# A change to a kernel

A Trainium2 kernel in raw Bass. Each change is traced through the code before it is run; then its result is given, and at the end why.

## The inputs

From the reference program:

~~~python
D_MODEL = 1024
BATCH = 1
SEQ = 512
DEPTH = 1
HEAD_DIM = 64
ROPE_DIM = HEAD_DIM // 4
ROPE_THETA = 500000.0
NORM_EPS = 1e-6
D_FF = 2816
NSA_HEADS = 8
NSA_KV_GROUPS = 2
NSA_HPG = NSA_HEADS // NSA_KV_GROUPS
CMP_BLOCK = 32
CMP_STRIDE = 16
CMP_HIDDEN = 2 * HEAD_DIM
SLC_BLOCK = 64
SLC_TOPN = 16
WIN = 512
Q_BLOCK = 128
FORCE = 1e9
DIL_PAIRS = ((128, 1), (512, 4), (2048, 16))
DIL_GROUPS = len(DIL_PAIRS)
DIL_HEADS = 4
DIL_BLOCK = 128
NSA_Q = NSA_HEADS * HEAD_DIM
NSA_KV = NSA_KV_GROUPS * HEAD_DIM
DIL_W = DIL_HEADS * HEAD_DIM
IN_SIZES = (NSA_Q, 6 * NSA_KV, 3 * NSA_HEADS, 3 * DIL_GROUPS * DIL_W, 2 * D_MODEL)
N_IN = sum(IN_SIZES)
NEG = -1e30
kernel_name = "hybrid_nsa_dilated_macaron_block"
_drawn_inputs = setup_inputs
def setup_inputs(seed: int = 0) -> dict:
    key = jax.random.key(seed)
    ks = jax.random.split(key, 20)
    f32 = jnp.float32
    def w(k, shape, fan_in):
        return jax.random.normal(k, shape, f32) * fan_in ** -0.5
    def gain(k, shape):
        return 1.0 + 0.02 * jax.random.normal(k, shape, f32)
    x = jax.random.normal(ks[0], (BATCH, SEQ, D_MODEL), f32)
    offset = jax.random.randint(ks[1], (BATCH, 1), 0, 4096, dtype=jnp.int32)
    positions = (offset + jnp.arange(SEQ, dtype=jnp.int32)[None, :]).astype(jnp.int32)
    return {
        "x": x,
        "positions": positions,
        "norm_ffn1": gain(ks[2], (DEPTH, D_MODEL)),
        "ffn1_w_in": w(ks[3], (DEPTH, D_MODEL, 2 * D_FF), D_MODEL),
        "ffn1_w_out": w(ks[4], (DEPTH, D_FF, D_MODEL), D_FF),
        "norm_mix": gain(ks[5], (DEPTH, D_MODEL)),
        "w_in": w(ks[6], (DEPTH, D_MODEL, N_IN), D_MODEL),
        "cmp_pos": 0.02 * jax.random.normal(ks[7], (DEPTH, 2, CMP_BLOCK, HEAD_DIM), f32),
        "cmp_w1": w(ks[8], (DEPTH, 2, CMP_BLOCK * HEAD_DIM, CMP_HIDDEN), CMP_BLOCK * HEAD_DIM),
        "cmp_w2": w(ks[9], (DEPTH, 2, CMP_HIDDEN, HEAD_DIM), CMP_HIDDEN),
        "w_branch_nsa": w(ks[10], (DEPTH, NSA_Q, D_MODEL), NSA_Q),
        "w_branch_dil": w(ks[11], (DEPTH, DIL_W, D_MODEL), DIL_W),
        "w_out": w(ks[12], (DEPTH, D_MODEL, D_MODEL), D_MODEL),
        "norm_ffn2": gain(ks[13], (DEPTH, D_MODEL)),
        "ffn2_w_in": w(ks[14], (DEPTH, D_MODEL, 2 * D_FF), D_MODEL),
        "ffn2_w_out": w(ks[15], (DEPTH, D_FF, D_MODEL), D_FF),
        "norm_final": gain(ks[16], (D_MODEL,)),
    }
def setup_inputs(seed=0):
    import zlib
    import numpy as np
    out = dict(_drawn_inputs(seed))
    spreads = {}
    factors = {'norm_ffn1': 6.455,
     'norm_mix': 8.0,
     'cmp_pos': 37.616,
     'norm_ffn2': 18.692,
     'norm_final': 8.163}
    for name, (base, spread) in spreads.items():
        noise = np.random.default_rng([zlib.crc32(name.encode()), seed]).standard_normal(out[name].shape)
        drawn = base * np.exp(spread * noise) if base else spread * noise
        out[name] = __import__('jax').numpy.asarray(drawn.astype(out[name].dtype))
    for name, factor in factors.items():
        out[name] = (out[name] * factor).astype(out[name].dtype)
    return out
~~~

## The kernel

This version passes the check below. Parts that the changes do not touch are left out, as marked.

~~~python
from contextlib import ExitStack
import numpy as np
import concourse.bass as bass
from concourse import mybir
ALU = mybir.AluOpType
ACT = mybir.ActivationFunctionType
AX = mybir.AxisListType
F32 = mybir.dt.float32
F32R = mybir.dt.float32r
BF16 = mybir.dt.bfloat16
I32 = mybir.dt.int32
P = 128
T = 512
D = 1024
FF = 2816
TT = T // P
KD = D // P
FT = FF // P
HALF = FT // 2
DH = 64
HPG = 4
NCMP = 31
NC = 32
KCOL = 512
GCOL = KCOL + 6 * P
DCOL = GCOL + 24
DW = 3 * 256
MCOL = DCOL + 3 * DW
SCALE = DH ** -0.5
EPS = 1e-6
BIG = 2.0 ** 100
THETA = 500000.0
TWO_PI = (6.28125, 0.0019350051879882812, 3.0199159819e-07)
MAGIC = 12582912.0
CLS = 4
BAND = T + CLS - 1
SLOT = 16 * P
NG = 24
VCOL = 2 * P + NG
# ... lines 40 to 61 left out
def build(nc, x, positions, norm_ffn1, ffn1_w_in, ffn1_w_out, norm_mix, w_in, cmp_pos, cmp_w1, cmp_w2,
# ... lines 63 to 65 left out
    with outer:
        def sem(name):
            return outer.enter_context(nc.semaphore(name))
        def sb(name, shape, dt=F32, scope=outer):
            return scope.enter_context(nc.sbuf_tensor(name, shape, dt))
        xT = sb("xT", [P, KD, T])
        xg_hi = sb("xg_hi", [P, KD, T], F32R)
        xg_lo = sb("xg_lo", [P, KD, T], F32R)
        w_raw = sb("w_raw", [P, 2, KD * VCOL])
        w_hi = sb("w_hi", [P, 2, KD * VCOL], F32R)
        w_lo = sb("w_lo", [P, 2, KD * VCOL], F32R)
        rstd_row = sb("rstd_row", [P, T])
        rstd_col = sb("rstd_col", [P, TT + CLS])
        cos_t = sb("cos_t", [P, T])
        sin_t = sb("sin_t", [P, T])
        sumsq = sb("sumsq", [P, T])
        square = sb("square", [P, 2, T])
        tmp_a = sb("tmp_a", [P, T])
        tmp_b = sb("tmp_b", [P, T])
        const = sb("const", [P, 2 * P + 4])
        vec_rows = sb("vec_rows", [64, P])
        vec_cols = sb("vec_cols", [P, 64])
        warm = sb("warm", [P, 1])
        norm_s = sb("norm_s", [P, 4, TT + CLS])
        gains = vec_cols[:, 0:32].rearrange("p (n m) -> p n m", n=4)
        pos_t = vec_cols[:, 32:64].rearrange("p (v j) -> p v j", v=2)
        ident = const[:, 0:P]
        ones = const[:, P:2 * P]
        freq = const[:, 2 * P:2 * P + 1]
        with ExitStack() as scope:
# ... lines 96 to 104 left out
            v_dil = sb("v_dil", [P, TT, 3, 256], F32, scope)
# ... lines 106 to 109 left out
            gates = sb("gates", [P, TT, 24], F32, scope)
            stat = sb("stat", [P, 2, 4, 4], F32, scope)
            mask = sb("mask", [P, 4 * P + BAND], BF16, scope)
            w2 = sb("w2", [P, 2, DH], F32, scope)
            hid = sb("hid", [DH, 2, P], F32, scope)
            hid_t = sb("hid_t", [P, 2, DH], F32, scope)
        with ExitStack() as scope:
            slots = [sb(f"slot_{i}", [P, T], F32R, scope) for i in range(28)]
        y_parts = [(slots[10 + c], slots[i]) for c, i in enumerate((3, 7, 8, 9, 16, 17))]
        merged = [(slots[18 + m], slots[i]) for m, i in enumerate((0, 1, 2, 4, 5, 6, 26, 27))]
        y_scope.close()
        cmp_w1_tiles = [probs[:, :, :].rearrange("p a c -> p (a c)").rearrange("p (j h) -> p j h", h=P),
                        v_dil[:, :, :, :].rearrange("p a b c -> p (a b c)")[:, 0:SLOT].rearrange("p (j h) -> p j h", h=P)]
        ident_b = mask[:, 0:P]
        causal_b = mask[:, P:2 * P]
        class_b = mask[:, 2 * P:3 * P]
        band_b = mask[:, 4 * P:4 * P + BAND]
        cmp_b = mask[:, 3 * P:4 * P]
        def of_class(t, r):
            return t.rearrange("p (i r) -> p r i", r=CLS)[:, r, :]
        ps = outer.enter_context(nc.psum_tensor("ps", [P, 8, T], F32))
        def ktiles(w):
            return w.rearrange("(k p) c -> p k c", p=P)
        win = ktiles(w_in[0])
        MU = []
        def columns(cols, c):
            MU.append((c * len(cols) * KD, [((i * KD * c, KD, c), win[:, :, at:at + c])
                                            for i, at in enumerate(cols)], True))
            return len(MU) - 1
        U_CTOK = columns([KCOL, KCOL + P], P)
        U_K = columns([KCOL + 2 * P, KCOL + 4 * P], P)
        MU.append((KD * VCOL, [((0, KD, VCOL), win[:, :, at:at + c], 0, to)
                               for at, c, to in ((KCOL + 3 * P, P, 0), (KCOL + 5 * P, P, P), (GCOL, NG, 2 * P))], True))
        U_V = len(MU) - 1
        U_Q = []
# ... lines 145 to 149 left out
        U_VD = [columns([DCOL + 2 * DW + g * 256, DCOL + 2 * DW + g * 256 + P], P) for g in range(3)]
        U_QK = [[columns([DCOL + g * 256 + hp * P, DCOL + DW + g * 256 + hp * P], P) for g in range(3)]
# ... lines 152 to 154 left out
        U_GM, U_BR = {}, {}
        def gate_unit(m):
            if m < KD:
                U_GM[m] = columns([MCOL + m * P, MCOL + D + m * P], P)
        gate_unit(0)
        gate_unit(1)
        for mm in range(KD // 2):
# ... lines 162 to 168 left out
        U_WO = []
        for mm in range(KD // 2):
# ... lines 171 to 173 left out
        FU = FT + 2 * KD
        MIX0 = FU
        FFN2 = MIX0 + len(MU)
        N_UNITS = FFN2 + FU
# ... lines 178 to 205 left out
        std_ready = sem("std_ready")
        diag_ready = sem("rstd_diagonal_ready")
        row_psum = sem("rstd_row_in_psum")
        row_ready = sem("rstd_row_ready")
# ... lines 210 to 215 left out
        proj_psum = sem("projection_in_psum")
        proj_read = sem("projection_read")
        swap_landed = sem("rope_pairs_swapped")
        sin_ready = sem("rope_sin_part_ready")
        cos_ready = sem("rope_cos_part_ready")
        rope_done = sem("rope_done")
        padded = sem("padding_cleared")
        tok_ready = sem("cmp_tokens_ready")
        hid_ready = sem("cmp_hidden_ready")
        hidt_psum = sem("cmp_hidden_t_in_psum")
        hidt_ready = sem("cmp_hidden_t_ready")
        cmp_psum = sem("cmp_kv_in_psum")
        cmp_ready = sem("cmp_kv_ready")
# ... lines 229 to 254 left out
        ITEMS = []
# ... lines 256 to 259 left out
        N_NSA = len(ITEMS)
# ... lines 261 to 263 left out
        def ends_pair(n):
            if n < N_NSA:
                return n // 10 if n % 10 == 9 else None
            return 4 + (n - N_NSA) // 8 if (n - N_NSA) % 8 == 7 else None
        Q_ROPE, Q_RAW, KS, KW = 0, 4, 8, 9
        QD = [10, 0]
        KDS = [13, 4]
        CH = [("t", U_CTOK, 0, "tok0"), ("t", U_CTOK, 1, "tok1"), ("t", U_K, 0, "ks"), ("t", U_K, 1, "kw")]
# ... lines 272 to 283 left out
        roped_slot = {n: (Q_ROPE + int(n[1]) if n[0] == "q" and len(n) == 2 else s)
                      for n, s in slot_of.items() if not n.startswith("tok")}
        ROPED = [c for c, ch in enumerate(CH) if ch[3] in roped_slot]
        last_chunk = {}
        for c, ch in enumerate(CH):
            last_chunk[ch[1]] = c
        def final_view(tt):
            return w_raw[:, tt // 2, (tt % 2) * D:(tt % 2) * D + D]
        def tile_of(t, m):
            return t[:, bass.ds(m, 1), :].rearrange("p a t -> p (a t)")
        def before_in_slot(j):
            return j - 2
# ... lines 296 to 310 left out
        def width_of(j):
            if MIX0 <= j < FFN2:
                return MU[j - MIX0][0]
            return SLOT if j - (FFN2 if j >= FFN2 else 0) < FT else HALF * P
        def ends_unit(c):
            return last_chunk[CH[c][1]] == c
        def chunks(a, b):
            return [("chunk", c) for c in range(a, b)]
        N_PRE = N_CH1 + 1
        C_V, C_Q = 4, 8
        STEPS = [("first_chunks",), ("chunk", 2, (0, KD // 2)), ("rstd",), ("chunk", 2, (KD // 2, KD)),
# ... lines 322 to 325 left out
        def pieces_of(c):
            k = KD // 2 if CH[c][0] == "n" else KD // 4
            return [(c, at, at + k) for at in range(0, KD, k)]
        PIECES = [piece for c in range(N_PRE, len(CH)) for piece in pieces_of(c)]
        N_QKV = sum(c < N_CH3 for c, _, _ in PIECES)
        QKV_STEPS, LAST_STEP = N_NSA + 2, len(ITEMS) - 2
# ... lines 332 to 341 left out
        def filled(n):
            c, part = FILL.get(n, (0, (0, 0)))
            return c if part[1] == KD else None
        def fill_of(c):
            return [n for n, (cc, _) in FILL.items() if cc == c]
        assert done == len(PIECES) and max(fill_of(N_CH2 - 1)) < N_NSA - 2 and max(fill_of(N_CH3 - 1)) < N_NSA + 5 \
            and max(FILL) < len(ITEMS) - 1
        assert max(fill_of(N_CH2)) >= 18 and max(fill_of(N_CH3 - 2)) >= 28
        def by_class(name):
            return name in ("vd1", "vd2")
        def bank_of(c):
            return c % 4 if c < N_PRE else 7
        def wo_bank(m):
            return m % 2 + (4 if m >= 4 else 0)
        def splits_y(n):
            return n - N_NSA - 9 if 0 <= n - N_NSA - 9 < 5 else None
        def merge_banks(m):
            return ((7, 2), 0) if m % 2 == 0 else ((6, 3), 4)
        def gate_args(m):
            return (tmp_a[:, :], tmp_b[:, :]) if m % 2 == 0 else (square[:, 0, :], square[:, 1, :])
        block = outer.enter_context(nc.Block())
        def load(sp, j, s, pieces):
            for piece in pieces:
                (at, k, c), src = piece[0], piece[1]
                p0 = piece[2] if len(piece) > 2 else 0
                rows = src.shape[0]
                dst = w_raw[p0:p0 + rows, s, at:at + k * c].rearrange("p (k c) -> p k c", k=k)
                if len(piece) > 3:
                    dst = dst[:, :, piece[3]:piece[3] + src.shape[2]]
                sp.dma_start(dst, src).then_inc(landed[s], 16)
        def sync_ffn(sp, base, wi, wd, before=None):
            wi, wd = ktiles(wi[0]), ktiles(wd[0])
            k0 = base
            def up(i, s, wait):
                f = 2 * i + s
                if wait:
                    sp.wait_ge(lo_ready, k0 + f - 1)
                load(sp, None, (base + s) % 2,
                     [((0, KD, P), wi[:, :, bass.ds(f * P, P)]), ((KD * P, KD, P), wi[:, :, bass.ds(f * P + FF, P)])])
# ... lines 381 to 394 left out
        def _(sp):
            xv = x[0].rearrange("(t p) d -> p t d", p=P)
            def x_half(h):
                cols = slice(h * D // 2, (h + 1) * D // 2)
                for tt in range(TT):
                    sp.dma_start(x_nat[:, tt, cols], xv[:, tt, cols]).then_inc(x_landed[h], 16)
            sync_ffn(sp, 0, ffn1_w_in, ffn1_w_out, x_half)
            for u, (_, pieces, _) in enumerate(MU):
                j = MIX0 + u
                sp.wait_ge(lo_ready, j - 1)
                load(sp, j, j % 2, pieces)
                if u == U_Q[0]:
                    sp.wait_ge(proj_read, 2)
                    for kv in range(2):
                        for par in range(2):
                            for g in range(2):
                                sp.dma_start(pool[par * DH:par * DH + DH, 12 + 2 * kv + g, 0:T - par],
                                             pool[g * DH:g * DH + DH, 10 + kv, par:T]).then_inc(tokens_landed, 16)
            sync_ffn(sp, FFN2, ffn2_w_in, ffn2_w_out)
            ov = out[0].rearrange("(t p) d -> p t d", p=P)
            for tt in range(TT):
                sp.wait_ge(fin_act, tt + 1)
                sp.wait_ge(fin_dve, tt + 1)
                sp.dma_start(ov[:, tt, :], final_view(tt)).then_inc(out_landed, 16)
            sp.wait_ge(out_landed, 16 * TT)
        def pool_squares(pe, n):
            for m in range(KD if n < 3 else KD - 1):
                v = KD * n + m
                pe.wait_ge(sq_ready, v + 1)
                if m == 0:
                    if n:
                        pe.wait_ge(col_psum, n)
                    nc.gpsimd.tensor_copy(sumsq[:, :], square[:, m % 2, :]).then_inc(acc_done, 1)
                else:
                    pe.wait_ge(acc_done, v)
                    nc.gpsimd.tensor_tensor(sumsq[:, :], sumsq[:, :], square[:, m % 2, :], ALU.add).then_inc(acc_done, 1)
        def pool_rope(pl, c):
            r = ROPED.index(c)
            x = pool[:, slot_of[CH[c][3]], :]
            pl.wait_ge(proj_read, c + 1)
            if r:
                pl.wait_ge(rope_done, r)
            for at in (0, DH):
                for i, j in ((0, 8), (8, 0)):
                    pl.dma_start(tmp_a[at + i:at + i + 8, :], x[at + j:at + j + 8, :]).then_inc(swap_landed, 16)
            nc.gpsimd.tensor_tensor(tmp_b[:, :], x, cos_t[:, :], ALU.mult).then_inc(cos_ready, 1)
            pl.wait_ge(swap_landed, 64 * (r + 1))
            nc.gpsimd.tensor_tensor(tmp_a[:, :], tmp_a[:, :], sin_t[:, :], ALU.mult).then_inc(sin_ready, 1)
            pl.wait_ge(cos_ready, r + 1)
            pl.wait_ge(sin_ready, r + 1)
            nc.gpsimd.tensor_tensor(pool[:, roped_slot[CH[c][3]], :], tmp_a[:, :], tmp_b[:, :], ALU.add).then_inc(rope_done, 1)
        @block.gpsimd
        def _(pl):
            pl.dma_start(cos_t[:, :].bitcast(I32), positions.broadcast_to([P, T])).then_inc(pos_landed, 16)
            pool_squares(pl, 0)
            pool_squares(pl, 1)
            pl.wait_ge(ffn_sems[0]["unit_done"], FU)
            pl.dma_start(mask[:, :], masks).then_inc(small_landed, 16)
            for kv, dst in enumerate(cmp_w1_tiles):
                pl.dma_start(dst, cmp_w1[0, kv].rearrange("(j q) h -> q j h", q=P)).then_inc(w1_landed, 16)
            pl.dma_start(w2[:, :, :], cmp_w2[0].rearrange("v h d -> h v d")).then_inc(small_landed, 16)
            nc.gpsimd.memset(k_cmp[:, :], 0.0)
            nc.gpsimd.memset(probs_t[:, :, :], 0.0).then_inc(padded, 1)
            for c in range(len(CH)):
                if c in ROPED:
                    pool_rope(pl, c)
            pool_squares(pl, 2)
            pool_squares(pl, 3)
        def act_split(act, j, it=0):
            s, k = j % 2, j
            if j >= N_UNITS:
                return
            act.wait_ge(landed[s], landed_at[j] + 32 * it)
            if k >= 2:
                done, value = release(before_in_slot(j))
                act.wait_ge(done, value + 2 * it)
            w = width_of(j)
            nc.scalar.activation(w_hi[:, s, 0:w], w_raw[:, s, 0:w], ACT.Copy).then_inc(hi_ready, 1)
        def act_first_hi(act, m):
            act.wait_ge(xt_psum, m + 1)
            nc.scalar.activation(xg_hi[:, m, :], ps[:, m, :], ACT.Copy, scale=gains[:, 0, m:m + 1]).then_inc(g_hi, 1)
        def act_square(act, m):
            act.wait_ge(x_new, m + 1)
            if m >= 2:
                act.wait_ge(acc_done, m - 1)
            nc.scalar.activation(square[:, m % 2, :], xT[:, m, :], ACT.Square).then_inc(sq_ready, 1)
        def act_gain(act, n, m0, it=0):
            m, v = m0 + it, KD * n + m0 + it
            act.wait_ge(x_new, v + 1)
            if KD * n + m0 >= 2:
                act.wait_ge(acc_done, v - 1)
            if n < 3:
                nc.scalar.activation(tile_of(xg_hi, m), tile_of(xT, m), ACT.Copy,
                                     scale=gains[:, n, bass.ds(m, 1)]).then_inc(g_hi, 1)
            nc.scalar.activation(square[:, m0 % 2, :], tile_of(xT, m), ACT.Square).then_inc(sq_ready, 1)
            if n == 3:
                nc.scalar.activation(tile_of(xT, m), tile_of(xT, m), ACT.Copy,
                                     scale=gains[:, n, bass.ds(m, 1)]).then_inc(z_ready, 1)
        def act_std(act, n):
            act.wait_ge(var_ready, n + 1)
            w = TT + CLS if n == 1 else TT
            nc.scalar.activation(norm_s[:, 1, 0:w], norm_s[:, 0, 0:w], ACT.Sqrt).then_inc(std_ready, 1)
        def act_ffn(act, i, base, norm):
            S = ffn_sems[i]
            def evac(f):
                act.wait_ge(S["gate_scaled"], f + 1)
                nc.scalar.activation(tmp_a[:, :], tmp_a[:, :], ACT.Silu).then_inc(S["silu_ready"], 1)
                act.wait_ge(S["prod_ready"], f + 1)
                nc.scalar.activation(tile_of(p_hi, f), tmp_b[:, :], ACT.Copy).then_inc(S["prod_hi"], 1)
            act_std(act, norm)
            act_split(act, base + 2)
            act_split(act, base + 3)
            evac(0)
            evac(1)
            with act.Fori(1, FT // 2 - 1) as it:
                for s in range(2):
                    act_split(act, base + s + 2, it)
                    evac(2 * it + s)
            for s in range(2):
                act_split(act, base + FT + s)
                evac(FT - 2 + s)
                if i == 0 and s:
                    act.wait_ge(rope_args, 1)
                    nc.scalar.activation(sin_t[:, :], sin_t[:, :], ACT.Sin, scale=0.5).then_inc(rope_sines, 1)
                    nc.scalar.activation(cos_t[:, :], cos_t[:, :], ACT.Sin).then_inc(rope_sines, 1)
            with act.Fori(0, KD // 2 - 1) as it:
                for ml in range(2):
                    act_split(act, base + FT + 2 * ml + 2, 2 * it)
                    act_split(act, base + FT + 2 * ml + 3, 2 * it)
                    act_gain(act, norm + 1, ml, 2 * it)
            for ml in range(2):
                for h in range(2):
                    act_split(act, base + FU - 2 + 2 * ml + h)
                act_gain(act, norm + 1, KD - 2 + ml)
                if ml == 0:
                    nc.scalar.activation(warm[:, :], ones[:, 0:1], ACT.Sqrt)
# ... lines 531 to 545 left out
        def act_copy_probs(act, n):
            it, e = ITEMS[n], n % 2
            act.wait_ge(trans_psum, n + 1)
            if n >= 2:
                act.wait_ge(pv_psum, n - 1)
            if it[0] == "cmp":
                nc.scalar.activation(probs_t[0:NC, e, 0:256], ps[0:NC, 4, 0:256], ACT.Copy).then_inc(pt_act, 1)
            else:
                nk = (it[3] + 1) * P if it[0] == "nsa" else T
                nc.scalar.activation(probs_t[:, e, 0:nk], ps[:, 4, 0:nk], ACT.Copy).then_inc(pt_act, 1)
        def act_y(act, n):
            act.wait_ge(pv_psum, n + 1)
            src, dst = ps[:, 6, :], y[:, ends_pair(n), :]
            if n >= N_NSA:
                src, dst = src.rearrange("p (r i) -> p r i", r=CLS), dst.rearrange("p (i r) -> p r i", r=CLS)
            nc.scalar.activation(dst, src, ACT.Copy).then_inc(y_read, 1)
        def act_sigmoid(act, m):
            if m >= 2:
                act.wait_ge(gm_scaled, m - 1)
            for i in range(2):
                last = nc.scalar.activation(gate_args(m)[i], gate_args(m)[i], ACT.Sigmoid)
            last.then_inc(sig_ready, 1)
        def act_split_y(act, c):
            act.wait_ge(y_read, c + 1)
            act.wait_ge(scores_psum, N_NSA + 8)
            nc.scalar.activation(y_parts[c][0][:, :], y[:, c, :], ACT.Copy).then_inc(y_hi_ready, 1)
# ... lines 572 to 588 left out
        def _(act):
# ... lines 590 to 643 left out
            for tt in range(TT):
                if tt == 0:
                    act_std(act, 3)
                act.wait_ge(fin_psum, tt + 1)
                act.wait_ge(row_ready, 4)
                nc.scalar.activation(final_view(tt)[:, 0:T], ps[:, 2 * tt, :], ACT.Copy,
                                     scale=rstd_col[:, tt:tt + 1]).then_inc(fin_act, 1)
        chain = [0]
        def link(dve, ins):
            chain[0] += 1
            ins.then_inc(dve_chain, 1)
            dve.wait_ge(dve_chain, chain[0])
        V = nc.vector
        def dve_split(dve, j, it=0, half=None):
            s, k = j % 2, j
            if j >= N_UNITS:
                return
            w = width_of(j)
            c = slice(0, w) if half is None else slice(half * w // 2, (half + 1) * w // 2)
            dve.wait_ge(hi_ready, k + 1 + 2 * it)
            lo = V.tensor_tensor(w_lo[:, s, c], w_raw[:, s, c], w_hi[:, s, c].bitcast(F32), ALU.subtract)
            if half != 0:
                lo.then_inc(lo_ready, 1)
        def dve_gain(dve, n, m0, it=0):
            m, v = m0 + it, KD * n + m0 + it
            if n < 3:
                dve.wait_ge(g_hi, v + 1)
                V.scalar_tensor_tensor(out=tile_of(xg_lo, m), in0=tile_of(xT, m), scalar=gains[:, n, bass.ds(m, 1)],
                                       in1=tile_of(xg_hi, m).bitcast(F32), op0=ALU.mult,
                                       op1=ALU.subtract).then_inc(g_lo, 1)
        def dve_rstd(dve, n):
            w = TT + CLS if n == 1 else TT
            var, std, inv, t = (norm_s[:, i, 0:w] for i in range(4))
            dve.wait_ge(col_psum, n + 1)
            V.tensor_scalar(var, ps[:, 7, 0:2 * w].rearrange("p (t two) -> p t two", two=2)[:, :, 0],
                            1.0 / D, EPS, ALU.mult, ALU.add).then_inc(var_ready, 1)
            dve.wait_ge(std_ready, n + 1)
            link(dve, V.reciprocal(inv, std))
            link(dve, V.tensor_tensor(t, inv, inv, ALU.mult))
            link(dve, V.tensor_tensor(t, t, var, ALU.mult))
            link(dve, V.tensor_scalar(t, t, -0.5, 1.5, ALU.mult, ALU.add))
            if n == 3:
                V.tensor_tensor(rstd_col[:, 0:w], inv, t, ALU.mult).then_inc(row_ready, 1)
                return
            link(dve, V.tensor_tensor(rstd_col[:, 0:w], inv, t, ALU.mult))
            for tt in range(TT):
                last = V.tensor_scalar(tmp_a[:, tt * P:tt * P + P], ident, rstd_col[:, tt:tt + 1], None, ALU.mult)
            last.then_inc(diag_ready, 1)
        def dve_row(dve, n):
            dve.wait_ge(row_psum, n + 1)
            V.tensor_copy(rstd_row[:, :], ps[:, 6, :]).then_inc(row_ready, 1)
            dve.wait_ge(row_ready, n + 1)
        def dve_ffn(dve, i, base, norm):
            S = ffn_sems[i]
            def evac(f, s):
                dve.wait_ge(S["unit_done"], f + 1)
                V.tensor_tensor(tmp_a[:, :], ps[:, 2 * s, :], rstd_row[:, :], ALU.mult).then_inc(S["gate_scaled"], 1)
                if not (isinstance(f, int) and f == 0):
                    dve.wait_ge(S["prod_lo"], f)
                V.tensor_tensor(tmp_b[:, :], ps[:, 2 * s + 1, :], rstd_row[:, :], ALU.mult).then_inc(S["value_scaled"], 1)
                dve.wait_ge(S["silu_ready"], f + 1)
                dve.wait_ge(S["value_scaled"], f + 1)
                V.tensor_tensor(tmp_b[:, :], tmp_a[:, :], tmp_b[:, :], ALU.mult).then_inc(S["prod_ready"], 1)
                dve.wait_ge(S["prod_hi"], f + 1)
                V.tensor_tensor(tile_of(p_lo, f), tmp_b[:, :], tile_of(p_hi, f).bitcast(F32),
                                ALU.subtract).then_inc(S["prod_lo"], 1)
            def residual(m0, it=0):
                v = KD * (norm + 1) + m0 + it
                dve.wait_ge(S["unit_done"], FT + 2 * (m0 + it + 1))
                V.scalar_tensor_tensor(out=tile_of(xT, m0 + it), in0=ps[:, 4 + m0 % 2, :], scalar=0.5,
                                       in1=tile_of(xT, m0 + it), op0=ALU.mult, op1=ALU.add).then_inc(x_new, 1)
                dve_gain(dve, norm + 1, m0, it)
            dve_rstd(dve, norm)
# ... lines 717 to 741 left out
        def dve_rope_tables(dve, part):
# ... lines 743 to 747 left out
            elif part == 1:
# ... lines 749 to 754 left out
                link(dve, V.scalar_tensor_tensor(out=turns, in0=angle, scalar=-1.0, in1=angle,
                                                 op0=ALU.mult, op1=ALU.max))
                V.tensor_scalar(cos_t[:, :], turns, -0.5, float(np.pi / 2), ALU.mult, ALU.add).then_inc(rope_args, 1)
                dve.wait_ge(rope_args, 1)
            else:
# ... lines 760 to 765 left out
        def dve_chunk(dve, c):
            kind, _, i, name = CH[c]
            dve.wait_ge(proj_psum, c + 1)
            b = bank_of(c)
            if kind == "n":
                dst = v_nsa[:, i, :, :].rearrange("p a c -> p (a c)") if name == "v" else v_dil[:, i, int(name[2]), :]
                at = TT + i if by_class(name) else i
                if name == "v":
                    V.tensor_scalar(gates[:, i, :], ps[:, b, 256:VCOL], rstd_col[:, i:i + 1], None, ALU.mult)
                V.tensor_scalar(dst, ps[:, b, 0:256], rstd_col[:, at:at + 1], None, ALU.mult).then_inc(proj_read, 1)
            elif name in ("gm0", "gm1", "gm2", "gm3"):
                if name == "gm0":
                    dve.wait_ge(rope_done, len(ROPED))
                m = int(name[2]) // 2
                V.tensor_tensor(gate_args(m)[i], ps[:, b, :], rstd_row[:, :], ALU.mult).then_inc(proj_read, 1)
            else:
                V.tensor_tensor(pool[:, slot_of[name], :], ps[:, b, :], rstd_row[:, :], ALU.mult).then_inc(proj_read, 1)
        def dve_tokens(dve):
            dve.wait_ge(tokens_landed, 16 * 8)
            dve.wait_ge(padded, 1)
            for kv in range(2):
                for g in range(2):
                    tv = pool[:, 12 + 2 * kv + g, :].rearrange("p (n j two) -> p j n two", n=NC, j=8)
                    av = probs_t[:, kv, 0:2 * 512].rearrange("p (j g n) -> p j g n", j=16, g=2)
                    for h in range(2):
                        last = V.tensor_tensor(
                            av[:, 8 * h:8 * h + 8, g, 0:NCMP], tv[:, :, h:h + NCMP, 0],
                            pos_t[:, kv, 8 * h:8 * h + 8].unsqueeze(2).broadcast_to([P, 8, NCMP]), ALU.add)
            last.then_inc(tok_ready, 1)
# ... lines 795 to 846 left out
        def dve_copy_probs(dve, n):
            it, e = ITEMS[n], n % 2
            dve.wait_ge(trans_psum, n + 1)
            if n >= 2:
                dve.wait_ge(pv_psum, n - 1)
            if it[0] == "cmp":
                V.tensor_copy(probs_t[0:NC, e, 256:T], ps[0:NC, 5, 256:T]).then_inc(pt_dve, 1)
                return
            nk = (it[3] + 1) * P if it[0] == "nsa" else 2 * P
            V.tensor_copy(probs_t[:, e, T:T + nk], ps[:, 5, 0:nk]).then_inc(pt_dve, 1)
        def dve_split_y(dve, c):
            dve.wait_ge(y_hi_ready, c + 1)
            V.tensor_tensor(y_parts[c][1][:, :], y[:, c, :], y_parts[c][0][:, :].bitcast(F32),
                            ALU.subtract).then_inc(y_lo_ready, 1)
# ... lines 861 to 884 left out
        def _(dve):
# ... lines 886 to 929 left out
            for m in range(KD):
# ... lines 931 to 938 left out
                dve.wait_ge(merge_read, m + 1)
                V.tensor_tensor(ga, ga, gb, ALU.add).then_inc(merged_ready, 1)
                dve.wait_ge(m_hi, m + 1)
                V.tensor_tensor(merged[m][1][:, :], ga, merged[m][0][:, :].bitcast(F32),
# ... lines 943 to 953 left out
            for m in range(KD):
                dve.wait_ge(wo_psum, m + 1)
                V.tensor_tensor(xT[:, m, :], ps[:, wo_bank(m), :], xT[:, m, :], ALU.add).then_inc(x_new, 1)
                dve_gain(dve, 2, m)
                if m % 2:
                    dve_split(dve, MIX0 + U_WO[m // 2] + 2)
            dve_ffn(dve, 1, FFN2, 2)
            dve_rstd(dve, 3)
            dve.wait_ge(row_ready, 4)
            for tt in range(TT):
                dve.wait_ge(fin_psum, tt + 1)
                V.tensor_scalar(final_view(tt)[:, T:D], ps[:, 2 * tt + 1, :], rstd_col[:, tt:tt + 1], None,
                                ALU.mult).then_inc(fin_dve, 1)
        mm = nc.tensor.matmul
        def three_pass(out, pairs, before=None, first=True, final=True):
            for i, ((ah, al), (bh, bl)) in enumerate(pairs):
                if before:
                    before(i)
                mm(out, ah, bh, start=(first and i == 0), stop=False)
                mm(out, ah, bl, start=False, stop=False)
                last = mm(out, al, bh, start=False, stop=(final and i == len(pairs) - 1))
            return last
        def wtile(s, at, c=P):
            return w_hi[:, s, at:at + c], w_lo[:, s, at:at + c]
        def pe_col(pe, n):
            pe.wait_ge(acc_done, KD * (n + 1))
            for tt in range(TT):
                last = mm(ps[:, 7, 2 * tt:2 * tt + 2], sumsq[:, tt * P:tt * P + P], ones[:, 0:2], start=True, stop=True)
            if n == 1:
                for c in range(CLS):
                    last = mm(ps[:, 7, 2 * (TT + c):2 * (TT + c) + 2], of_class(sumsq[:, :], c), ones[:, 0:2],
                              start=True, stop=True)
            last.then_inc(col_psum, 1)
        def pe_row(pe, n):
            pe.wait_ge(diag_ready, n + 1)
            for tt in range(TT):
                last = mm(ps[:, 6, tt * P:tt * P + P], ones, tmp_a[:, tt * P:tt * P + P], start=True, stop=True)
            last.then_inc(row_psum, 1)
        def part_of(hi_lo):
            return hi_lo[0][:, :], hi_lo[1][:, :]
        def pe_final(tt, m):
            return nc.tensor.transpose(ps[:, 2 * tt + m // 4, (m % 4) * P:(m % 4) * P + P],
                                       xT[:, m, tt * P:tt * P + P], ident)
        def pe_final_early(pe):
            pe.wait_ge(z_ready, KD - 1)
            for tt in range(TT):
                for m in range(KD - 1):
                    if m < 4 or tt < 2:
                        pe_final(tt, m)
        def moving(k):
            return xg_hi[:, k, :], xg_lo[:, k, :]
        def two_products(out, sl, before):
            for k in range(KD):
                before(k)
                for i in range(2):
                    last = three_pass(out[i], [(wtile(sl, (i * KD + k) * P), moving(k))], first=k == 0, final=k == KD - 1)
                    if k == KD - 1:
                        yield last
        def pe_ffn(pe, i, base, norm):
            S = ffn_sems[i]
# ... lines 1014 to 1065 left out
        def pe_chunk(pe, c, part=(0, KD)):
# ... lines 1067 to 1069 left out
            if part[0] == 0 and bank_of(c) == 7:
                pe.wait_ge(proj_read, c)
            elif part[0] == 0 and c >= 4:
                pe.wait_ge(proj_read, c - 3)
            if kind == "t":
                pairs = [(wtile(sl, (i * KD + k) * P), moving(k)) for k in range(*part)]
                last = three_pass(bank, pairs, first=part[0] == 0, final=part[1] == KD)
            else:
                def wm(t, k):
                    if name == "v":
                        return t[:, sl, k * VCOL:(k + 1) * VCOL]
                    return t[:, sl, 0:SLOT].rearrange("p (i k r) -> p i k r", i=2, k=KD)[:, :, k, :]
                def tokens(t, k):
                    return of_class(t[:, k, :], i) if by_class(name) else t[:, k, i * P:i * P + P]
                out_ = bank[:, 0:VCOL] if name == "v" else bank[:, 0:256].rearrange("p (i r) -> p i r", i=2)
                last = three_pass(out_, [((tokens(xg_hi, k), tokens(xg_lo, k)), (wm(w_hi, k), wm(w_lo, k)))
                                         for k in range(*part)], first=part[0] == 0, final=part[1] == KD)
            if part[1] == KD:
                last.then_inc(proj_psum, 1)
        def pe_scores(pe, n):
# ... lines 1090 to 1102 left out
            if it[0] == "nsa":
                _, hh, g, qt = it
                if g == 0 and qt == 0:
                    pe.wait_ge(rope_done, 3 + hh)
                rows, nk = slice(g * DH, g * DH + DH), (qt + 1) * P
                for i, keys in enumerate((KS, KW)):
# ... lines 1109 to 1114 left out
            rows = slice(hl * DH, hl * DH + DH)
            if n == N_NSA:
                pe.wait_ge(rope_done, ROPED.index(N_CH2))
            if n == N_NSA + 8:
                pe.wait_ge(rope_done, len(ROPED))
            q, k = ([pool[rows, s[hp] + g, :] for g in range(3)] for s in (QD, KDS))
            mm(ps[:, b, :], of_class(q[0], c), k[0], start=True, stop=False)
            mm(ps[:, b, :], ident_b, band_b[:, CLS - 1 - c:CLS - 1 - c + T], start=False, stop=True)
            for g, kept in ((1, causal_b), (2, class_b)):
                out_ = ps[:, b + 1, (g - 1) * P:g * P]
                mm(out_, of_class(q[g], c), of_class(k[g], c), start=True, stop=False)
                last = mm(out_, ident_b, kept, start=False, stop=True)
            last.then_inc(scores_psum, 1)
        def pe_transpose_probs(pe, n):
            it, e = ITEMS[n], n % 2
            pe.wait_ge(scaled_ready, n + 1)
            if n:
                pe.wait_ge(pt_act, n)
                pe.wait_ge(pt_dve, n)
            if it[0] == "cmp":
                for qt in range(TT):
                    last = nc.tensor.transpose(ps[0:NC, 4 + qt // 2, qt * P:qt * P + P],
                                               probs[:, e, qt * NC:qt * NC + NC], ident)
                last.then_inc(trans_psum, 1)
                return
            for i in range(2):
                for kt in range(it[3] + 1 if it[0] == "nsa" else (TT, 2)[i]):
                    last = nc.tensor.transpose(ps[:, 4 + i, kt * P:kt * P + P],
                                               probs[:, e, i * T + kt * P:i * T + kt * P + P], ident)
            last.then_inc(trans_psum, 1)
        def pe_values(pe, n):
# ... lines 1146 to 1151 left out
            if it[0] == "cmp":
                g = it[2]
                mm(ps[g * DH:g * DH + DH, 6, :], v_cmp[:, g, :], probs_t[0:NC, e, 0:T],
                   start=True, stop=False).then_inc(pv_psum, 1)
                return
            if it[0] == "nsa":
# ... lines 1158 to 1161 left out
                        last = mm(out_, v_nsa[:, kt, i, g * DH:g * DH + DH],
                                  probs_t[:, e, i * T + kt * P:i * T + kt * P + P],
                                  start=False, stop=(i == 1 and kt == qt and qt == TT - 1))
                last.then_inc(pv_psum, 1)
                return
            _, hp, hl, c = it
            out_ = ps[hl * DH:hl * DH + DH, 6, c * P:c * P + P]
            cols = slice(hp * P + hl * DH, hp * P + hl * DH + DH)
            terms = [(0, kt, kt * P) for kt in range(TT)] + [(1, c, T), (2, c, T + P)]
            for j, (g, kt, at) in enumerate(terms):
                last = mm(out_, v_dil[:, kt, g, cols], probs_t[:, e, at:at + P], start=(j == 0), stop=(j == len(terms) - 1))
            last.then_inc(pv_psum, 1)
        def pe_fill(pe, n):
            c, part = FILL[n]
            pe.wait_ge(lo_ready, MIX0 + CH[c][1] + 1)
            pe_chunk(pe, c, part)
        def pe_attend(pe, a, b):
# ... lines 1179 to 1189 left out
            pe.wait_ge(lo_ready, MIX0 + U_GM[2] + 1)
            pe.wait_ge(proj_read, len(CH))
            pe_merge_gate(pe, 2, 0)
            pe_values(pe, b - 1)
            pe_merge_gate(pe, 2, 1)
        def pe_merge_gate(pe, m, i):
            sl = (MIX0 + U_GM[m]) % 2
            last = three_pass(ps[:, merge_banks(m)[0][i], :], [(wtile(sl, (i * KD + k) * P), moving(k)) for k in range(KD)])
            if i:
                last.then_inc(gm_psum, 1)
        @block.tensor
        def _(pe):
            pe.wait_ge(const_landed, 16)
            for h in range(2):
# ... lines 1204 to 1210 left out
                if h == 0:
                    pe.wait_ge(vec_landed, 16 * 5)
                    nc.tensor.transpose(ps[:, 7, 0:64], vec_rows[:, :], ident[0:64, 0:64]).then_inc(gains_psum, 1)
            pe_ffn(pe, 0, 0, 0)
            for step in STEPS:
# ... lines 1216 to 1321 left out
_INS = ["x", "positions", "norm_ffn1", "ffn1_w_in", "ffn1_w_out", "norm_mix", "w_in", "cmp_pos", "cmp_w1",
        "cmp_w2", "w_branch_nsa", "w_branch_dil", "w_out", "norm_ffn2", "ffn2_w_in", "ffn2_w_out", "norm_final"]
def kernel(**inputs):
# ... lines 1325 to 1328 left out
    def give(name, a):
        arrays[name] = a
        args.append(nc.dram_tensor(name, a.shape, mybir.dt.from_np(a.dtype), kind="ExternalInput").ap())
# ... lines 1332 to 1336 left out
    args.append(nc.dram_tensor("out_0", (1, T, D), F32, kind="ExternalOutput").ap())
# ... lines 1338 to 1341 left out
~~~

## The check

Each version is built for the chip and then run in the instruction-level simulator with its race detector on. The run must end, and the outputs must be finite and agree with the reference within bounds. A version can fail by a data race, a semaphore race, a deadlock, NaN or inf, wrong values, a read of memory that it has not written, or a refusal by the build. The simulator fills memory that was never written with NaN and refuses most reads of bytes that still belong to an earlier tile. The race detector takes semaphore waits and drains, with what follows from them, as order. Queue order serves between TensorE's matmuls and transposes, except in the row-tile case below; on another engine it does not order a compute instruction's write after an earlier compute instruction's read, whatever the distance. It also counts as data races, when nothing orders them, two engines on one PSUM bank and 32-partition quadrant, reads included; two matmuls from different row tiles of one tiling mode into one bank and quadrant; and two Pool instructions in which different Q7 cores both read or both write the same 16 partitions, the cores being counted from each operand's start partition. A wait on an engine's compute instruction covers its earlier compute instructions. Most reads of SBUF or PSUM bytes last written under another tensor's name are refused, padding included.

## Change 1, to the kernel above

~~~diff
--- before.py
+++ after.py
@@ -69,24 +69,26 @@
         def sb(name, shape, dt=F32, scope=outer):
             return scope.enter_context(nc.sbuf_tensor(name, shape, dt))
         xT = sb("xT", [P, KD, T])
+        const = sb("const", [P, 2 * P + 4])
+        vec_rows = sb("vec_rows", [64, P])
+        norm_s = sb("norm_s", [P, 4, TT])
+        rstd_col = sb("rstd_col", [P, TT])
+        warm = sb("warm", [P, 1])
+        sb("pad_before_operands", [P, 56])
         xg_hi = sb("xg_hi", [P, KD, T], F32R)
         xg_lo = sb("xg_lo", [P, KD, T], F32R)
         w_raw = sb("w_raw", [P, 2, KD * VCOL])
         w_hi = sb("w_hi", [P, 2, KD * VCOL], F32R)
         w_lo = sb("w_lo", [P, 2, KD * VCOL], F32R)
         rstd_row = sb("rstd_row", [P, T])
-        rstd_col = sb("rstd_col", [P, TT + CLS])
         cos_t = sb("cos_t", [P, T])
         sin_t = sb("sin_t", [P, T])
         sumsq = sb("sumsq", [P, T])
         square = sb("square", [P, 2, T])
         tmp_a = sb("tmp_a", [P, T])
         tmp_b = sb("tmp_b", [P, T])
-        const = sb("const", [P, 2 * P + 4])
-        vec_rows = sb("vec_rows", [64, P])
         vec_cols = sb("vec_cols", [P, 64])
-        warm = sb("warm", [P, 1])
-        norm_s = sb("norm_s", [P, 4, TT + CLS])
+        sb("pad_before_scopes", [P, 192])
         gains = vec_cols[:, 0:32].rearrange("p (n m) -> p n m", n=4)
         pos_t = vec_cols[:, 32:64].rearrange("p (v j) -> p v j", v=2)
         ident = const[:, 0:P]
@@ -113,6 +115,7 @@
             w2 = sb("w2", [P, 2, DH], F32, scope)
             hid = sb("hid", [DH, 2, P], F32, scope)
             hid_t = sb("hid_t", [P, 2, DH], F32, scope)
+            v_stage = sb("v_stage", [P, TT, 256], F32, scope)
         with ExitStack() as scope:
             slots = [sb(f"slot_{i}", [P, T], F32R, scope) for i in range(28)]
         y_parts = [(slots[10 + c], slots[i]) for c, i in enumerate((3, 7, 8, 9, 16, 17))]
@@ -125,8 +128,6 @@
         class_b = mask[:, 2 * P:3 * P]
         band_b = mask[:, 4 * P:4 * P + BAND]
         cmp_b = mask[:, 3 * P:4 * P]
-        def of_class(t, r):
-            return t.rearrange("p (i r) -> p r i", r=CLS)[:, r, :]
         ps = outer.enter_context(nc.psum_tensor("ps", [P, 8, T], F32))
         def ktiles(w):
             return w.rearrange("(k p) c -> p k c", p=P)
@@ -219,6 +220,7 @@
         sin_ready = sem("rope_sin_part_ready")
         cos_ready = sem("rope_cos_part_ready")
         rope_done = sem("rope_done")
+        class_landed = sem("dilated_values_by_class_landed")
         padded = sem("padding_cleared")
         tok_ready = sem("cmp_tokens_ready")
         hid_ready = sem("cmp_hidden_ready")
@@ -349,6 +351,9 @@
         assert max(fill_of(N_CH2)) >= 18 and max(fill_of(N_CH3 - 2)) >= 28
         def by_class(name):
             return name in ("vd1", "vd2")
+        def roped_by_class(name):
+            return name[1] == "d" and (name[0] == "q" or name[3] != "0")
+        N_BY_CLASS = sum(by_class(ch[3]) for ch in CH)
         def bank_of(c):
             return c % 4 if c < N_PRE else 7
         def wo_bank(m):
@@ -442,7 +447,18 @@
             nc.gpsimd.tensor_tensor(tmp_a[:, :], tmp_a[:, :], sin_t[:, :], ALU.mult).then_inc(sin_ready, 1)
             pl.wait_ge(cos_ready, r + 1)
             pl.wait_ge(sin_ready, r + 1)
-            nc.gpsimd.tensor_tensor(pool[:, roped_slot[CH[c][3]], :], tmp_a[:, :], tmp_b[:, :], ALU.add).then_inc(rope_done, 1)
+            out_, a, b = pool[:, roped_slot[CH[c][3]], :], tmp_a[:, :], tmp_b[:, :]
+            if roped_by_class(CH[c][3]):
+                out_ = out_.rearrange("p (r i) -> p i r", r=CLS)
+                a, b = (t.rearrange("p (i r) -> p i r", r=CLS) for t in (a, b))
+            nc.gpsimd.tensor_tensor(out_, a, b, ALU.add).then_inc(rope_done, 1)
+        def pool_values_by_class(pl, c):
+            _, _, tt, name = CH[c]
+            pl.wait_ge(proj_read, c + 1)
+            n = P // CLS
+            for r in range(CLS):
+                pl.dma_start(v_dil[tt * n:tt * n + n, r, int(name[2]), :],
+                             v_stage[r:P:CLS, tt, :]).then_inc(class_landed, 16)
         @block.gpsimd
         def _(pl):
             pl.dma_start(cos_t[:, :].bitcast(I32), positions.broadcast_to([P, T])).then_inc(pos_landed, 16)
@@ -458,6 +474,8 @@
             for c in range(len(CH)):
                 if c in ROPED:
                     pool_rope(pl, c)
+                elif by_class(CH[c][3]):
+                    pool_values_by_class(pl, c)
             pool_squares(pl, 2)
             pool_squares(pl, 3)
         def act_split(act, j, it=0):
@@ -492,8 +510,7 @@
                                      scale=gains[:, n, bass.ds(m, 1)]).then_inc(z_ready, 1)
         def act_std(act, n):
             act.wait_ge(var_ready, n + 1)
-            w = TT + CLS if n == 1 else TT
-            nc.scalar.activation(norm_s[:, 1, 0:w], norm_s[:, 0, 0:w], ACT.Sqrt).then_inc(std_ready, 1)
+            nc.scalar.activation(norm_s[:, 1, :], norm_s[:, 0, :], ACT.Sqrt).then_inc(std_ready, 1)
         def act_ffn(act, i, base, norm):
             S = ffn_sems[i]
             def evac(f):
@@ -672,10 +689,9 @@
                                        in1=tile_of(xg_hi, m).bitcast(F32), op0=ALU.mult,
                                        op1=ALU.subtract).then_inc(g_lo, 1)
         def dve_rstd(dve, n):
-            w = TT + CLS if n == 1 else TT
-            var, std, inv, t = (norm_s[:, i, 0:w] for i in range(4))
+            var, std, inv, t = (norm_s[:, i, :] for i in range(4))
             dve.wait_ge(col_psum, n + 1)
-            V.tensor_scalar(var, ps[:, 7, 0:2 * w].rearrange("p (t two) -> p t two", two=2)[:, :, 0],
+            V.tensor_scalar(var, ps[:, 7, 0:2 * TT].rearrange("p (t two) -> p t two", two=2)[:, :, 0],
                             1.0 / D, EPS, ALU.mult, ALU.add).then_inc(var_ready, 1)
             dve.wait_ge(std_ready, n + 1)
             link(dve, V.reciprocal(inv, std))
@@ -683,9 +699,9 @@
             link(dve, V.tensor_tensor(t, t, var, ALU.mult))
             link(dve, V.tensor_scalar(t, t, -0.5, 1.5, ALU.mult, ALU.add))
             if n == 3:
-                V.tensor_tensor(rstd_col[:, 0:w], inv, t, ALU.mult).then_inc(row_ready, 1)
+                V.tensor_tensor(rstd_col[:, :], inv, t, ALU.mult).then_inc(row_ready, 1)
                 return
-            link(dve, V.tensor_tensor(rstd_col[:, 0:w], inv, t, ALU.mult))
+            link(dve, V.tensor_tensor(rstd_col[:, :], inv, t, ALU.mult))
             for tt in range(TT):
                 last = V.tensor_scalar(tmp_a[:, tt * P:tt * P + P], ident, rstd_col[:, tt:tt + 1], None, ALU.mult)
             last.then_inc(diag_ready, 1)
@@ -769,10 +785,13 @@
             b = bank_of(c)
             if kind == "n":
                 dst = v_nsa[:, i, :, :].rearrange("p a c -> p (a c)") if name == "v" else v_dil[:, i, int(name[2]), :]
-                at = TT + i if by_class(name) else i
+                if by_class(name):
+                    dst = v_stage[:, i, :]
+                    if name == "vd2":
+                        dve.wait_ge(class_landed, 16 * CLS * (i + 1))
                 if name == "v":
                     V.tensor_scalar(gates[:, i, :], ps[:, b, 256:VCOL], rstd_col[:, i:i + 1], None, ALU.mult)
-                V.tensor_scalar(dst, ps[:, b, 0:256], rstd_col[:, at:at + 1], None, ALU.mult).then_inc(proj_read, 1)
+                V.tensor_scalar(dst, ps[:, b, 0:256], rstd_col[:, i:i + 1], None, ALU.mult).then_inc(proj_read, 1)
             elif name in ("gm0", "gm1", "gm2", "gm3"):
                 if name == "gm0":
                     dve.wait_ge(rope_done, len(ROPED))
@@ -979,10 +998,6 @@
             pe.wait_ge(acc_done, KD * (n + 1))
             for tt in range(TT):
                 last = mm(ps[:, 7, 2 * tt:2 * tt + 2], sumsq[:, tt * P:tt * P + P], ones[:, 0:2], start=True, stop=True)
-            if n == 1:
-                for c in range(CLS):
-                    last = mm(ps[:, 7, 2 * (TT + c):2 * (TT + c) + 2], of_class(sumsq[:, :], c), ones[:, 0:2],
-                              start=True, stop=True)
             last.then_inc(col_psum, 1)
         def pe_row(pe, n):
             pe.wait_ge(diag_ready, n + 1)
@@ -1080,7 +1095,7 @@
                         return t[:, sl, k * VCOL:(k + 1) * VCOL]
                     return t[:, sl, 0:SLOT].rearrange("p (i k r) -> p i k r", i=2, k=KD)[:, :, k, :]
                 def tokens(t, k):
-                    return of_class(t[:, k, :], i) if by_class(name) else t[:, k, i * P:i * P + P]
+                    return t[:, k, i * P:i * P + P]
                 out_ = bank[:, 0:VCOL] if name == "v" else bank[:, 0:256].rearrange("p (i r) -> p i r", i=2)
                 last = three_pass(out_, [((tokens(xg_hi, k), tokens(xg_lo, k)), (wm(w_hi, k), wm(w_lo, k)))
                                          for k in range(*part)], first=part[0] == 0, final=part[1] == KD)
@@ -1118,11 +1133,12 @@
             if n == N_NSA + 8:
                 pe.wait_ge(rope_done, len(ROPED))
             q, k = ([pool[rows, s[hp] + g, :] for g in range(3)] for s in (QD, KDS))
-            mm(ps[:, b, :], of_class(q[0], c), k[0], start=True, stop=False)
+            cols = slice(c * P, c * P + P)
+            mm(ps[:, b, :], q[0][:, cols], k[0], start=True, stop=False)
             mm(ps[:, b, :], ident_b, band_b[:, CLS - 1 - c:CLS - 1 - c + T], start=False, stop=True)
             for g, kept in ((1, causal_b), (2, class_b)):
                 out_ = ps[:, b + 1, (g - 1) * P:g * P]
-                mm(out_, of_class(q[g], c), of_class(k[g], c), start=True, stop=False)
+                mm(out_, q[g][:, cols], k[g][:, cols], start=True, stop=False)
                 last = mm(out_, ident_b, kept, start=False, stop=True)
             last.then_inc(scores_psum, 1)
         def pe_transpose_probs(pe, n):
@@ -1165,6 +1181,8 @@
                 last.then_inc(pv_psum, 1)
                 return
             _, hp, hl, c = it
+            if n == N_NSA:
+                pe.wait_ge(class_landed, 16 * CLS * N_BY_CLASS)
             out_ = ps[hl * DH:hl * DH + DH, 6, c * P:c * P + P]
             cols = slice(hp * P + hl * DH, hp * P + hl * DH + DH)
             terms = [(0, kt, kt * P) for kt in range(TT)] + [(1, c, T), (2, c, T + P)]
~~~

### Trace

1. The diff, hunk by hunk.
   - SBUF declarations: `const`, `vec_rows`, `norm_s`, `rstd_col` and `warm` move before `xg_hi`. `norm_s` and `rstd_col` shrink from 8 columns to 4, and two pads appear.
   - `v_stage` [P, 4, 256] F32 is added in the scope that holds `v_dil` and `hid_t`, 4096 bytes per partition.
   - `of_class` is removed.
   - Semaphore `class_landed` is added.
   - `roped_by_class` and `N_BY_CLASS` are added.
   - `pool_rope`: the final add writes its slot in class order for some chunks.
   - `pool_values_by_class`: four DMAs per chunk from `v_stage` to `v_dil`, +16 each on `class_landed`. The Pool loop calls it.
   - `act_std`, `dve_rstd`, `pe_col`: the class-wise statistics go.
   - `dve_chunk`: vd1 and vd2 go to `v_stage[:, i, :]`, and vd2 waits on `class_landed`.
   - `pe_chunk`: the tokens are always plain tiles.
   - `pe_scores`: `of_class` reads become contiguous slices.
   - `pe_values`: one wait on `class_landed` at `n == N_NSA`.

2. Statistics. `pe_col` now writes PSUM bank 7 columns 0 to 7, and `dve_rstd` reads `ps[:, 7, 0:2 * TT]` with step two, columns 0, 2, 4, 6. `norm_s[:, i, :]` is 4 wide and `rstd_col[:, :]` is 4 wide. Printed readers use `rstd_col[:, tt:tt + 1]` and `rstd_col[:, i:i + 1]` with tt, i at most 3. Nothing printed reads column 4 or above, and the shapes match.

3. The `of_class` removal. The printed callers were `pe_col`, `pe_chunk` and `pe_scores`, and each is rewritten in the diff. `act_y` makes its own rearrange. Parts of `pe_scores`, `pe_values` and `pe_chunk` are left out, so a hidden caller cannot be excluded, but no printed line shows one.

4. Class order of q and k. Token 4i+r must land in column r·128+i. The output view is `"p (r i) -> p i r"`, and the inputs are viewed `"p (i r) -> p i r"`; both have shape [128, 128, 4]. Element (i=1, r=2) reads column 6 and writes column 257. The reader `q[0][:, cols]` with c=2 takes columns 256 to 383, and column 257 is class 2, index 1, as `of_class` gave. For g=0 the keys must stay in token order, because `k[0]` is read whole; `name[3] != "0"` does that if the fourth letter is the group. The names are in left-out lines. Values for `act_y` are unchanged, since each output column block c still holds class c.

5. Could the permuted write in place clobber x before it is read? The reads of x are the swap DMAs and the cos product. `pl.wait_ge(swap_landed, 64 * (r + 1))` and `pl.wait_ge(cos_ready, r + 1)` both precede the add. Every operand starts at partition 0, so each Q7 core stays on its own 16 partitions. The swap semaphore never has two chunks' DMAs pending, because chunk r+1 issues only after the wait of chunk r on the same Pool queue. No fault here.

6. Value mapping. Token tile tt, partition p holds token 128·tt+p, class p mod 4, index 32·tt+p//4. The DMA writes `v_dil[tt * n:tt * n + n, r, g, :]` with n=32 from `v_stage[r:P:CLS, tt, :]`. For tt=1, r=3: source partitions 3, 7, ..., 127, destination 32 to 63, class 3. That is right. The source steps 4 rows in dim 0 only, and a DMA is not a compute operand; the Trainium skill warns only about later dims that step partitions. The destination covers 4×32 partitions in four classes, so all of `v_dil` for g=1 and 2 is written under its own name.

7. Reuse of `v_stage`. There are four slots, one per token tile. A vd1 chunk i writes `v_stage[:, i, :]`, and the vd2 chunk i overwrites the same slot. A write-after-read on the DMA source must be ordered. The ordering line is `dve.wait_ge(class_landed, 16 * CLS * (i + 1))`, that is 64, 128, 192, 256 for i = 0..3.

8. Which increments are pending at that wait? The two units come from `U_VD`, one per g, with two weight slots, so chunks run vd1 tiles 0..3 and later vd2 tiles 0..3. The exact `CH` lines are left out, but the wait values fit only this order. Pool for vd1 tile 0 waits `proj_read >= c + 1`, issues four DMAs, then goes on to tile 1 with only its `proj_read` wait, and so on. Nothing on Pool waits on `class_landed`. By DVE's vd2 chunk 0, all four vd1 chunks have been evacuated, so up to 16 DMAs worth 256 may be in flight together on one semaphore.

9. Does `class_landed >= 64` then mean tile 0 has been read? The DMAs run on engines that finish independently. The Trainium skill's DMA page states that with two DMAs in flight on one semaphore a wait for an intermediate value can pass on a later DMA's increments, and that completion is not FIFO per issuing engine. Sixty-four can be made of increments from tiles 0, 1, 2 and 3 mixed. So the wait is met by different sets of increments.

10. Does some other wait restore the order? DVE's wait on `rope_done`, another tie to the Pool queue, comes only at `gm0`, after the vd2 chunks. `proj_psum` comes from TensorE, which does not observe `class_landed` before `n == N_NSA`. Nothing printed closes it.

11. Later trips. For i=1 the wait is 128, with tiles 1 to 3 of vd1 and tile 0 of vd2 possibly pending. For i=3 the wait is 256, and vd2 tiles 0 to 2 may already have added to the count while vd1 tile 3 has not finished. Every one of the four waits is ambiguous. By contrast `swap_landed` waits for everything issued so far, and so does the PE wait below.

12. The PE wait is 16·4·8 = 512, the grand total of `class_landed` for eight by-class chunks, so it is exact. Could it hang? Pool handles chunks in order, each needing only `proj_read` and its own DMAs; vd2's DVE wait needs vd1 DMAs issued earlier on Pool. No cycle appears in the printed lines; the left-out parts of `dve_attend` and `pe_attend` are not judged.

13. Space: `v_stage` adds 4 KiB and the pads about 1 KiB in total; the full sum cannot be formed from printed lines. The scope already holds large tensors, and `slots` takes 56 KiB in another scope.

14. Weighing. The mapping, shapes and rope order hold where they can be seen. The fault is the four intermediate waits on `class_landed` while several DMAs share it. The consequence is also an unordered overwrite of `v_stage` against DMA reads, but the wait itself comes before that write, so the semaphore fault should be met first. The forecast is a semaphore race at the first vd2 chunk.

Verdict before the run: it fails with a semaphore race (chance of passing: 12 in 100).

### Result

The version failed with a semaphore race.

~~~text
SemaphoreRace: DVE (I-2248) waits for semaphore $151 dilated_values_by_class_landed >= 64, which can be met by Pool (I-462) (incremented it to 16), Pool (I-463) (incremented it to 32), Pool (I-464) (incremented it to 48), Pool (I-465) (incremented it to 64) and also by Pool (I-477) (incremented it to 208), Pool (I-478) (incremented it to 224), Pool (I-479) (incremented it to 240), Pool (I-480) (incremented it to 256): on hardware the wait may pass after either.
~~~

## Why change 1 failed

Another version passed the same check. Against the failing version:

~~~diff
--- before.py
+++ after.py
@@ -220,7 +220,7 @@
         sin_ready = sem("rope_sin_part_ready")
         cos_ready = sem("rope_cos_part_ready")
         rope_done = sem("rope_done")
-        class_landed = sem("dilated_values_by_class_landed")
+        class_landed = [sem(f"dilated_values_by_class_landed_{tt}") for tt in range(TT)]
         padded = sem("padding_cleared")
         tok_ready = sem("cmp_tokens_ready")
         hid_ready = sem("cmp_hidden_ready")
@@ -353,7 +353,6 @@
             return name in ("vd1", "vd2")
         def roped_by_class(name):
             return name[1] == "d" and (name[0] == "q" or name[3] != "0")
-        N_BY_CLASS = sum(by_class(ch[3]) for ch in CH)
         def bank_of(c):
             return c % 4 if c < N_PRE else 7
         def wo_bank(m):
@@ -458,7 +457,7 @@
             n = P // CLS
             for r in range(CLS):
                 pl.dma_start(v_dil[tt * n:tt * n + n, r, int(name[2]), :],
-                             v_stage[r:P:CLS, tt, :]).then_inc(class_landed, 16)
+                             v_stage[r:P:CLS, tt, :]).then_inc(class_landed[tt], 16)
         @block.gpsimd
         def _(pl):
             pl.dma_start(cos_t[:, :].bitcast(I32), positions.broadcast_to([P, T])).then_inc(pos_landed, 16)
@@ -788,7 +787,7 @@
                 if by_class(name):
                     dst = v_stage[:, i, :]
                     if name == "vd2":
-                        dve.wait_ge(class_landed, 16 * CLS * (i + 1))
+                        dve.wait_ge(class_landed[i], 16 * CLS)
                 if name == "v":
                     V.tensor_scalar(gates[:, i, :], ps[:, b, 256:VCOL], rstd_col[:, i:i + 1], None, ALU.mult)
                 V.tensor_scalar(dst, ps[:, b, 0:256], rstd_col[:, i:i + 1], None, ALU.mult).then_inc(proj_read, 1)
@@ -1182,7 +1181,8 @@
                 return
             _, hp, hl, c = it
             if n == N_NSA:
-                pe.wait_ge(class_landed, 16 * CLS * N_BY_CLASS)
+                for tt in range(TT):
+                    pe.wait_ge(class_landed[tt], 16 * CLS * 2)
             out_ = ps[hl * DH:hl * DH + DH, 6, c * P:c * P + P]
             cols = slice(hp * P + hl * DH, hp * P + hl * DH + DH)
             terms = [(0, kt, kt * P) for kt in range(TT)] + [(1, c, T), (2, c, T + P)]
~~~

`pool_values_by_class` issues four DMAs per chunk, each ending `.then_inc(class_landed, 16)`, all on one semaphore. Pool waits only for `proj_read` between tiles, so the four vd1 tiles put 16 DMAs, worth 256, on it with no wait on their completion.

At vd2 tile 0, DVE runs `dve.wait_ge(class_landed, 16 * CLS * (i + 1))`, that is 64, meaning that tile 0's four DMAs have finished reading `v_stage`. The message lists I-462 to I-465 (counted to 64) and I-477 to I-480 (208 to 256): the last four are vd1 tile 3's. Either set can supply the 64.

The deciding rule is in the message, and the DMA page of the Trainium skill agrees: DMAs finish independently, and a shared count below the total of those in flight does not say which has landed. A chip could be harmed: DVE could overwrite `v_stage` while a slow DMA still reads vd1 values (not run).

The repair gives each tile its own semaphore. At `class_landed[i] >= 64` only vd1 tile i's DMAs can have been issued on it, since vd2 tile i's wait for a later `proj_read`. That cures the fault. The starting kernel had neither the staging buffer nor these DMAs; it selected the tokens with `of_class`.

The trace in hindsight. The forecast was right. Steps 8 and 9 decided it: 16 DMAs on one counter, and 64 being reachable from mixed tiles.

Step 12's total, 16·4·8 = 512, agrees with the repair's `16 * CLS * 2` on each of four semaphores, 128·4.

Step 4 rested on chunk names in left-out lines and step 8 on an inferred chunk order. The passing version keeps the class-order rope, the `v_stage` mapping, the smaller statistics and the space, so its pass settles steps 2 to 6 and 13 for the simulator. The unordered overwrite named in step 14 goes in the passing version with the same repair.

To carry over. When a change adds several DMAs that increment one semaphore, check that every increment which a wait on it does not count is ordered after that wait or after the increments that the wait counts; where neither holds, give each in-flight buffer slot its own semaphore.
